# A change to a kernel

A Trainium2 kernel in Tile. Each change is traced through the code before it is run; then its result is given, and at the end why.

## The inputs

From the reference program:

~~~python
D_MODEL = 1024
BATCH = 1
SEQ = 1024
DEPTH = 2
GRID_W = 64
CTX_LEN = 256
N_MOD = 6
EPS = 1e-6
MLA_HEADS = 8
MLA_NOPE = 64
MLA_ROPE = 32
MLA_V = 64
MLA_Q_LORA = 256
MLA_KV_LORA = 128
ROPE_BASE = 10000.0
Q_BLOCK = 128
CONV_CH = 256
CONV_K = 31
HY_CH = 256
HY_ORDER = 2
HY_SHORT_K = 3
HY_EMB = 33
HY_BANDS = 16
HY_HID = 64
HY_DECAY_SLOW = 3.07
HY_DECAY_FAST = 15.35
MLA_OUT = MLA_HEADS * MLA_V
MIX_WIDTH = MLA_OUT + CONV_CH + HY_CH
OFF_KV = MLA_Q_LORA
OFF_CONV = OFF_KV + MLA_KV_LORA + MLA_ROPE
OFF_HY = OFF_CONV + 2 * CONV_CH
IN_COLS = OFF_HY + (HY_ORDER + 1) * HY_CH
N_EXPERTS = 16
EXPERT_FF = 1024
CAPACITY_FACTOR = 2
kernel_name = 'hybrid_mla_conformer_hyena_ec_block'
~~~

The reference program's inputs, by name, type and shape:

~~~text
x: float32 [1, 1024, 1024]
c: float32 [1, 1024]
ctx: float32 [1, 256, 1024]
c_ctx: float32 [1024]
mod_w: float32 [2, 1024, 6144]
mod_b: float32 [2, 6144]
norm1_g: float32 [2, 1024]
w_in: float32 [2, 1024, 1696]
q_a_g: float32 [2, 256]
w_q_b: float32 [2, 256, 768]
kv_a_g: float32 [2, 128]
w_kv_b: float32 [2, 128, 1024]
conv_dw_w: float32 [2, 31, 256]
conv_dw_b: float32 [2, 256]
conv_ln_g: float32 [2, 256]
conv_ln_b: float32 [2, 256]
hy_short_w: float32 [2, 3, 768]
hy_short_b: float32 [2, 768]
hy_w1: float32 [2, 33, 64]
hy_b1: float32 [2, 64]
hy_w2: float32 [2, 64, 64]
hy_b2: float32 [2, 64]
hy_w3: float32 [2, 64, 1024]
hy_sin_freq: float32 [2, 2, 64]
hy_decay: float32 [2, 256]
hy_skip: float32 [2, 2, 256]
group_norm_g: float32 [2, 1024]
w_out: float32 [2, 1024, 1024]
norm2_g: float32 [2, 1024]
router_w: float32 [2, 1024, 16]
w_gate: float32 [2, 16, 1024, 1024]
w_up: float32 [2, 16, 1024, 1024]
w_down: float32 [2, 16, 1024, 1024]
final_norm_g: float32 [1024]
~~~

## The kernel

This version passes the check below. Parts that the changes do not touch are left out, as marked.

~~~python
import math
from contextlib import ExitStack
import numpy as np
import concourse.bass as bass
import concourse.tile as tile
from concourse import bacc as _bacc
from concourse import mybir
from concourse.bass_utils import run_bass_kernel_spmd as _run
from concourse.masks import make_identity
F32 = mybir.dt.float32
F32R = mybir.dt.float32r
U32 = mybir.dt.uint32
AF = mybir.ActivationFunctionType
ALU = mybir.AluOpType
AX = mybir.AxisListType
EPS = 1e-6
ATT_SCALE = 96.0 ** -0.5
PADW = 15 + 1024 + 15 + 256 + 15
def _bc(ap, n):
    return bass.AP(tensor=ap.tensor, offset=ap.offset, ap=[[0, n]] + [list(x) for x in ap.ap])
class Kernel:
    def __init__(self, nc, tc, A, out, es, dbg=None):
        self.nc, self.tc, self.A, self.out, self.dbg = nc, tc, A, out, dbg or {}
        self.T, self.S, self.V, self.G = nc.tensor, nc.scalar, nc.vector, nc.gpsimd
        self.pp = None
        self.dp = es.enter_context(tc.tile_pool(name="dram", bufs=1, space=bass.MemoryType.DRAM))
        self.cp = es.enter_context(tc.tile_pool(name="const", bufs=1))
        self.n = 0
    def pool(self, es, name, bufs=2):
        return es.enter_context(self.tc.tile_pool(name=name, bufs=bufs, reuse_waits="tile"))
    def banks(self, es, **tags):
        assert sum(tags.values()) <= 8
        self.n += 1
        pool = es.enter_context(self.tc.tile_pool(name=f"psum{self.n}", bufs=1, space=bass.MemoryType.PSUM, reuse_waits="tile"))
        def ps(tag, shape=(128, 512)):
            self.n += 1
            return pool.tile(list(shape), F32, name=f"{tag}{self.n}", tag=tag, bufs=tags[tag])
        return ps
    def t(self, pool, shape, dt, tag, bufs=None):
        self.n += 1
        return pool.tile(list(shape), dt, name=f"{tag}_{self.n}", tag=tag, bufs=bufs)
    def dump(self, name, ap):
        if name in self.dbg:
            self.nc.sync.dma_start(self.dbg[name], ap)
    def hilo(self, hi, lo, src):
        self.S.activation(hi, src, AF.Copy)
        self.V.tensor_tensor(lo, src, hi.bitcast(F32), ALU.subtract)
    def mm3(self, out, ah, al, bh, bl, first, last):
        mm = self.T.matmul
        mm(out, ah, bh, start=first, stop=False, skip_group_check=True)
        mm(out, ah, bl, start=False, stop=False, skip_group_check=True)
        mm(out, al, bh, start=False, stop=last, skip_group_check=True)
    def mm(self, out, a, b, first=True, last=True):
        self.T.matmul(out, a, b, start=first, stop=last, skip_group_check=True)
    def rsqrt(self, out, ss):
        n = out.shape[-1]
        self.G.tensor_scalar(out, ss, EPS, None, ALU.add)
        self.G.tensor_tensor(out, out, self.mhalf[: out.shape[0], :n], ALU.pow)
    def consts(self):
        nc, A, cp = self.nc, self.A, self.cp
# ... lines 61 to 64 left out
        self.ones = self.t(cp, [128, 32], F32, "ones")
# ... lines 66 to 80 left out
        self.yd = [self.t(d, [8, 128, 1280], F32, f"yd{l}") for l in range(2)]
        self.xd = [self.t(d, [1280 - 256 * l, 1024], F32, f"xd{l}") for l in range(2)]
        self.hd = [self.t(d, [1280 - 256 * l, 1024], F32, f"hd{l}") for l in range(2)]
    def mod(self, l):
        nc, A = self.nc, self.A
        with ExitStack() as es:
            P = self.pool(es, f"mod{l}", 2)
            ps = self.banks(es, acc=4, row=2)
            for v in range(6):
                acc = [ps("acc") for _ in range(2)]
# ... lines 91 to 114 left out
    def sin(self, P, out, x, n):
        V = self.V
        k = self.t(P, [64, n], F32, "sk")
        MAGIC = 12582912.0
        V.tensor_scalar(k, x, 1.0 / (2 * math.pi), MAGIC, ALU.mult, ALU.add)
        V.tensor_scalar(k, k, -MAGIC, None, ALU.add)
        c1 = 6.28125
        c2 = float(_r12(np.float64(2 * math.pi - c1)))
        c3 = 2 * math.pi - c1 - c2
        V.scalar_tensor_tensor(x, k, -c1, x, ALU.mult, ALU.add)
        V.scalar_tensor_tensor(x, k, -c2, x, ALU.mult, ALU.add)
        V.scalar_tensor_tensor(x, k, -c3, x, ALU.mult, ALU.add)
        V.tensor_scalar(x, x, 3.1415925, -3.1415925, ALU.min, ALU.max)
        self.S.activation(out, x, AF.Sin)
    def filters(self, l):
        nc, A, S, V, G = self.nc, self.A, self.S, self.V, self.G
        nts = 10 if l == 0 else 8
        npos = 128 * nts
        with ExitStack() as es:
            P = self.pool(es, f"filt{l}", 1)
# ... lines 135 to 155 left out
            for k in range(2):
                K = 33 if k == 0 else 64
# ... lines 158 to 191 left out
            def spectra(lo_t, nk, gdst, units, mats, nrmp, n):
# ... lines 193 to 224 left out
                for u, (nm, ex, m, kind, unit) in enumerate(units):
                    W = self.t(P, [128, 2, nk, 128], F32R, "fw", bufs=3)
# ... lines 227 to 266 left out
    def win(self, l, M):
        nc, A, S, V, G = self.nc, self.A, self.S, self.V, self.G
        last = l == 1
        with ExitStack() as es:
            H = self.pool(es, f"hT{l}", 1)
# ... lines 272 to 276 left out
            with ExitStack() as es2:
                P = self.pool(es2, f"qkv{l}", 2)
# ... lines 279 to 289 left out
                for g0, g1 in ((0, 4), (4, 8), (8, 10)):
                    ctx = g0 == 8
                    N = 128 * (g1 - g0)
                    xs = []
                    for i in range(g0, g1):
# ... lines 295 to 305 left out
                        V.tensor_scalar(x, x, r, None, ALU.mult)
                        xs.append(x)
                    a, b = (2, 3) if ctx else (0, 1)
                    for k in range(8):
                        p = ps("t")
                        for i, x in enumerate(xs):
                            self.T.transpose(p[:, 128 * i:128 * i + 128], x.rearrange("p (f k) -> p k f", k=8)[:, k, :], self.ident)
                        sl = slice(128 * g0, 128 * g0 + N)
                        v = self.t(P, [128, 512], F32, "hv", bufs=3)
                        S.activation(hh[:, k, sl], p[:, :N], AF.Identity, bias=cols[:, b, k:k + 1], scale=cols[:, a, k:k + 1])
                        V.tensor_scalar(v[:, :N], p[:, :N], cols[:, a, k:k + 1], cols[:, b, k:k + 1], ALU.mult, ALU.add)
                        V.tensor_tensor(hl[:, k, sl], v[:, :N], hh[:, k, sl].bitcast(F32), ALU.subtract)
                    noq = ctx and last
                    c0 = 256 if noq else 0
                    tq = [None if noq and f < 2 else ps("q") for f in range(4)]
                    for i in range(g0, g1):
                        p = ps("mm")
                        for k in range(8):
                            self.mm3(p[:, c0:448], hh[:, k, 128 * i:128 * i + 128], hl[:, k, 128 * i:128 * i + 128],
                                     wh[:, k, c0:448], wl[:, k, c0:448], k == 0, k == 7)
                        st = self.t(P, [128, 2], F32, "st2", bufs=4)
                        r = self.t(P, [128, 2], F32, "rst2", bufs=4)
                        jk = self.t(P, [128, 256], F32, "junk2")
                        u = self.t(P, [128, 448], F32, "uqkv")
                        if not noq:
                            S.activation(jk, p[:, 0:256], AF.Square, scale=1.0 / 16, accum_out=st[:, 0:1])
                        S.activation(jk[:, 0:128], p[:, 256:384], AF.Square, scale=128.0 ** -0.5, accum_out=st[:, 1:2])
                        self.rsqrt(r[:, int(noq):2], st[:, int(noq):2])
                        if not noq:
                            S.activation(u[:, 0:256], p[:, 0:256], AF.Copy, scale=r[:, 0:1])
                        S.activation(u[:, 256:384], p[:, 256:384], AF.Copy, scale=r[:, 1:2])
                        if ctx:
                            V.tensor_copy(u[:, 384:416], p[:, 384:416])
# ... lines 339 to 343 left out
                        for f in range(4):
                            if tq[f] is None:
                                continue
                            w = 128 if f < 3 else 32
                            self.T.transpose(tq[f][0:w, 128 * j:128 * j + 128], u[:, 128 * f:128 * f + w], self.ident)
                    for f in range(3):
                        if tq[f] is None:
                            continue
                        dh, dl = (M["qh"][:, f, sl], M["ql"][:, f, sl]) if f < 2 else (M["kvh"][:, sl], M["kvl"][:, sl])
                        S.activation(dh, tq[f][:, :N], AF.Copy, scale=gq[:, f:f + 1])
                        V.scalar_tensor_tensor(dl, tq[f][:, :N], gq[:, f:f + 1], dh.bitcast(F32), ALU.mult, ALU.subtract)
                    self.hilo(M["krh"][64:96, sl], M["krl"][64:96, sl], tq[3][0:32, :N])
            with ExitStack() as es2:
                P = self.pool(es2, f"wfm{l}", 2)
                ps = self.banks(es2, mm=8)
                sc = self.t(P, [128, 6, 4], F32, "scols", bufs=1)
                nc.sync.dma_start(sc, A["hy_short"][l])
                pad = M["pad"]
                V.memset(pad, 0.0)
                chunks = [(0, 512), (512, 512)] + ([] if last else [(1024, 256)])
                th = None
                for m in range(10):
                    wr = self.t(P, [128, 8, 128], F32, "wfr")
                    nc.sync.dma_start(wr, A["w_fm"][l][m])
                    wh = self.t(P, [128, 8, 128], F32R, "wfh")
                    wl = self.t(P, [128, 8, 128], F32R, "wfl")
                    self.hilo(wh, wl, wr)
                    pss = []
                    for c, N in chunks:
                        p = ps("mm")
                        for k in range(8):
                            self.mm3(p[:, :N], wh[:, k, :], wl[:, k, :], hh[:, k, c:c + N], hl[:, k, c:c + N], k == 0, k == 7)
                        pss.append(p)
                    if m in (0, 2):
                        th = self.t(P, [128, 1280], F32, "th")
                        for (c, N), p in zip(chunks, pss):
                            S.activation(th[:, c:c + N], p[:, :N], AF.Tanh, scale=0.5)
                    elif m in (1, 3):
                        for (c, N), p in zip(chunks, pss):
                            o = 15 + c if c < 1024 else 30 + c
                            V.scalar_tensor_tensor(pad[:, m // 2, o:o + N], th[:, c:c + N], 1.0, p[:, :N], ALU.add, ALU.mult)
                    else:
                        h = m - 4
# ... lines 387 to 399 left out
    def conv(self, l, M, P, ps):
        nc, A, S, V, G = self.nc, self.A, self.S, self.V, self.G
        last = l == 1
        nt = 8 if last else 10
        n = 1024 if last else 1024 + 15 + 256
        w = self.t(P, [128, 2, 35], F32, "cw", bufs=1)
        nc.sync.dma_start(w, A["conv_cols"][l])
        w2 = self.t(P, [128, 2, 35], F32, "cw2", bufs=1)
        V.tensor_scalar(w2, w, 0.5, None, ALU.mult)
        pad = M["pad"]
        acc = []
        for ct in range(2):
            a = self.t(P, [128, 1295], F32, f"cacc{ct}", bufs=1)
            V.tensor_scalar(a[:, :n], pad[:, ct, 0:n], w2[:, ct, 0:1], w[:, ct, 31:32], ALU.mult, ALU.add)
            for k in range(1, 31):
                V.scalar_tensor_tensor(a[:, :n], pad[:, ct, k:k + n], w2[:, ct, k:k + 1], a[:, :n], ALU.mult, ALU.add)
            acc.append(a)
        for i in range(nt):
            o = 128 * i if i < 8 else 1039 + 128 * (i - 8)
            p = ps("p")
            for ct in range(2):
                self.T.transpose(p[:, 128 * ct:128 * ct + 128], acc[ct][:, o:o + 128], self.ident)
            bs = self.t(P, [128, 6], F32, "bs")
            mv = self.t(P, [128, 2], F32, "mv")
            r = self.t(P, [128, 1], F32, "cr")
            V.bn_stats(bs, p[:, 0:256])
            V.bn_aggr(mv, bs)
            self.rsqrt(r, mv[:, 1:2])
            xh = self.t(P, [128, 256], F32, "cxh")
            V.tensor_scalar(xh, p[:, 0:256], mv[:, 0:1], r, ALU.subtract, ALU.mult)
            pb = ps("p", (128, 2, 128))
            zz = self.t(P, [128, 2, 128], F32, "czz")
            for ct in range(2):
                self.T.transpose(pb[:, ct, :], xh[:, 128 * ct:128 * ct + 128], self.ident)
            for ct in range(2):
                S.activation(zz[:, ct, :], pb[:, ct, :], AF.Identity, bias=w2[:, ct, 33:34], scale=w2[:, ct, 32:33])
            th = self.t(P, [128, 2, 128], F32, "cth")
            y = self.t(P, [128, 2, 128], F32, "cy")
            S.activation(th, zz, AF.Tanh)
            V.scalar_tensor_tensor(y, th, 1.0, zz, ALU.add, ALU.mult)
            nc.sync.dma_start(self.yd[l][4:6, :, 128 * i:128 * i + 128].rearrange("c p t -> p c t"), y)
    def mla(self, l, M):
        nc, A, S, V, G = self.nc, self.A, self.S, self.V, self.G
        last = l == 1
        with ExitStack() as es:
            P = self.pool(es, f"mla{l}", 2)
            C = self.pool(es, f"conv{l}", 2)
            ps = self.banks(es, s=3, o=2, den=1, p=2)
            tab = self.t(P, [128, 1280], F32, "tab", bufs=1)
            nc.sync.dma_start(tab, A["k_tab"])
            seld = self.t(P, [128, 2, 128], F32, "seld", bufs=1)
            nc.sync.dma_start(seld, A["k_seld"])
            K, Q, QC = [], [], []
            for s in range(2):
                kh = self.t(P, [128, 1280], F32R, f"Kh{s}", bufs=1)
                kl = self.t(P, [128, 1280], F32R, f"Kl{s}", bufs=1)
                V.memset(kh[96:128, :].bitcast(F32), 1.0)
                V.memset(kl[96:128, :].bitcast(F32), 0.0)
                S.activation(kh[64:96, :], M["krh"][64:96, :].bitcast(F32), AF.Copy)
                S.activation(kl[64:96, :], M["krl"][64:96, :].bitcast(F32), AF.Copy)
                K.append((kh, kl))
                qh = self.t(P, [128, 1024], F32R, f"Qh{s}", bufs=1)
                ql = self.t(P, [128, 1024], F32R, f"Ql{s}", bufs=1)
                V.memset(ql[96:128, :].bitcast(F32), 0.0)
                Q.append((qh, ql))
                if not last:
                    qh = self.t(P, [128, 256], F32R, f"QCh{s}", bufs=1)
                    ql = self.t(P, [128, 256], F32R, f"QCl{s}", bufs=1)
                    V.memset(ql[96:128, :].bitcast(F32), 0.0)
                    QC.append((qh, ql))
            wr = self.t(P, [128, 512], F32, "wvr", bufs=1)
            nc.sync.dma_start(wr, A["w_v"][l])
            wh = self.t(P, [128, 512], F32R, "wvh", bufs=1)
            wl = self.t(P, [128, 512], F32R, "wvl", bufs=1)
            self.hilo(wh, wl, wr)
            Vt = self.t(P, [128, 10, 512], F32, "Vt", bufs=1)
            for i in range(10):
                p = ps("p")
                s = slice(128 * i, 128 * i + 128)
                self.mm3(p, M["kvh"][:, s], M["kvl"][:, s], wh, wl, True, True)
                S.activation(Vt[:, i, :], p, AF.Copy)
            for hp in range(4):
                wr = self.t(P, [128, 128], F32, "wkr")
                nc.sync.dma_start(wr, A["w_k"][l][hp])
                wh = self.t(P, [128, 128], F32R, "wkh")
                wl = self.t(P, [128, 128], F32R, "wkl")
                self.hilo(wh, wl, wr)
                for c, N in ((0, 512), (512, 512), (1024, 256)):
                    p = ps("p")
                    s = slice(c, c + N)
                    self.mm3(p[:, :N], wh, wl, M["kvh"][:, s], M["kvl"][:, s], True, True)
                    for j in range(2):
                        self.hilo(K[j][0][0:64, s], K[j][1][0:64, s], p[64 * j:64 * j + 64, :N])
                for j in range(2):
                    hd = 2 * hp + j
                    wr = self.t(P, [128, 2, 128], F32, "wqr")
                    nc.sync.dma_start(wr, A["w_q"][l][hd])
                    wh = self.t(P, [128, 2, 128], F32R, "wqh")
                    wl = self.t(P, [128, 2, 128], F32R, "wql")
                    self.hilo(wh, wl, wr)
                    for c, N in ((0, 512), (512, 512), (1024, 256))[: 2 if last else 3]:
                        p = ps("p")
                        s = slice(c, c + N)
                        for k in range(2):
                            self.mm3(p[:, :N], wh[:, k, :], wl[:, k, :], M["qh"][:, k, s], M["ql"][:, k, s], k == 0, k == 1)
                        tq = self.t(P, [96, 512], F32, "tq")
                        dh, dl = (Q[j][0][0:96, s], Q[j][1][0:96, s]) if c < 1024 else (QC[j][0][0:96, :], QC[j][1][0:96, :])
                        if c < 1024:
                            t2 = self.t(P, [96, 512], F32, "tq2")
                            V.tensor_tensor(tq, p[0:96, :], tab[0:96, s], ALU.mult)
                            V.tensor_tensor(t2[64:96, :], p[96:128, :], tab[96:128, s], ALU.mult)
                            G.tensor_tensor(tq[64:96, :], tq[64:96, :], t2[64:96, :], ALU.add)
                            self.hilo(dh, dl, tq)
                        else:
                            self.hilo(dh, dl, p[0:96, :N])
                self.attend(P, ps, l, hp, K, Q, Vt, seld, 1024, range(10), 0)
                if not last:
                    self.attend(P, ps, l, hp, K, QC, Vt, seld, 256, range(8, 10), 1024)
            self.conv(l, M, C, ps)
        self.dump(f"yd{l}", self.yd[l])
    def attend(self, P, ps, l, hp, K, Q, Vt, seld, nq, kts, base):
        nc, A, S, V, G = self.nc, self.A, self.S, self.V, self.G
        k0, nk = 128 * kts[0], 128 * len(kts)
        qt = nq // 128
        kch = [(c, min(512, k0 + nk - c)) for c in range(k0, k0 + nk, 512)]
        qch = [(c, min(512, nq - c)) for c in range(0, nq, 512)]
        for j in range(2):
            mx = self.t(P, [128, 8, 3], F32, "mx")
            for q in range(qt):
                for n, (c, N) in enumerate(kch):
                    p = ps("p")
                    self.mm(p[:, :N], Q[j][0][0:96, 128 * q:128 * q + 128], K[j][0][0:96, c:c + N])
                    V.tensor_reduce(mx[:, q, n:n + 1], p[:, :N], AX.X, ALU.max)
            mz = self.t(P, [128, 8, 32], F32, "mz")
            V.memset(mz, 0.0)
            m1 = self.t(P, [128, 8], F32, "m1")
            V.tensor_reduce(m1[:, :qt], mx[:, :qt, :len(kch)], AX.X, ALU.max)
            V.tensor_scalar(mz[:, :qt, 0], m1[:, :qt], -1.0, None, ALU.mult)
            for c, N in qch:
                p = ps("p")
                for q in range(c // 128, (c + N) // 128):
                    self.T.transpose(p[0:32, 128 * q - c:128 * q - c + 128], mz[:, q, :], self.ident)
                S.activation(Q[j][0][96:128, c:c + N], p[0:32, :N], AF.Copy)
        oacc = [ps("o") for _ in qch]
        den = ps("den")
        nq2 = len(qch)
        for kt in kts:
            pts = []
            for ci, (c, N) in enumerate(qch):
                for j in range(2):
                    p = ps("s")
                    s = slice(128 * kt, 128 * kt + 128)
                    self.mm3(p[:, :N], K[j][0][:, s], K[j][1][:, s], Q[j][0][:, c:c + N], Q[j][1][:, c:c + N], True, True)
                    pt = self.t(P, [128, 512], F32, "pt", bufs=8)
                    S.activation(pt[:, :N], p[:, :N], AF.Exp, scale=ATT_SCALE)
                    pts.append((ci, j, N, pt))
            f, e = kt == kts[0], kt == kts[-1]
            for ci, j, N, pt in pts:
                hd = 2 * hp + j
                self.mm(oacc[ci][64 * j:64 * j + 64, :N], Vt[:, kt, 64 * hd:64 * hd + 64], pt[:, :N], f, e)
            if (kt - kts[0]) % 2 == 0:
                prev = pts
                continue
            for (ci, j, N, pt), (_, _, _, pv) in zip(pts, prev):
                r = 32 * (nq2 * j + ci)
                sm = self.t(P, [128, 512], F32, "psum", bufs=4)
                G.tensor_tensor(sm[:, :N], pv[:, :N], pt[:, :N], ALU.add)
                self.mm(den[r:r + 32, :N], self.ones, sm[:, :N], kt == kts[1], e)
        rows = 64 * nq2
        N = qch[0][1]
        rd = self.t(P, [128, 512], F32, "rd")
        V.reciprocal(rd[:rows, :N], den[:rows, :N])
        for ci, (c, N) in enumerate(qch):
            p = ps("p")
            sd = seld[:rows, ci, :] if nq2 == 2 else self.seldc[:rows, :]
            self.mm(p[:, :N], sd, rd[:rows, :N])
            bc = self.t(P, [128, 512], F32, "bc")
            S.activation(bc[:, :N], p[:, :N], AF.Copy)
            o = self.t(P, [128, 512], F32, "ao")
            V.tensor_tensor(o[:, :N], oacc[ci][:, :N], bc[:, :N], ALU.mult)
            nc.sync.dma_start(self.yd[l][hp][:, base + c:base + c + N], o[:, :N])
    def hyena(self, l):
        nc, A, S, V, G = self.nc, self.A, self.S, self.V, self.G
        last = l == 1
        n = 1024 if last else 1280
        with ExitStack() as es:
            P = self.pool(es, f"hy{l}", 2)
            ps = self.banks(es, t=2, x=2, acc=4)
            D = {}
            for nm, k, m in (("C45", 4, 512), ("S45", 4, 512), ("C2", 2, 256), ("C4", 2, 256), ("S2", 2, 256), ("S4", 2, 256),
                             ("C2i", 2, 256), ("S2i", 2, 256)):
                d = self.t(P, [128, 2, k, m], F32R, f"d{nm}", bufs=1)
                G.dma_start(d, A[f"k_{nm}"])
                D[nm] = d
            if not last:
                dc = self.t(P, [128, 2, 6, 128], F32R, "dctx", bufs=1)
                G.dma_start(dc, A["k_dctx"])
# ... lines 597 to 599 left out
            def transposed(src, nb, tag):
                hi = self.t(P, [128, nb, 256], F32R, tag + "h", bufs=1)
                lo = self.t(P, [128, nb, 256], F32R, tag + "l", bufs=1)
                for b in range(0, nb, 2):
                    w = min(2, nb - b)
                    p = ps("t", (128, 2, 256))
                    for t in range(w):
                        for ct in range(2):
                            self.T.transpose(p[:, t, 128 * ct:128 * ct + 128], src[ct][:, 128 * (b + t):128 * (b + t) + 128], self.ident)
                    self.hilo(hi[:, b:b + w, :], lo[:, b:b + w, :], p[:, :w, :])
                return hi, lo
            def product(px, gt):
                x = px.rearrange("p (s c) -> p s c", s=2)
                m1 = self.t(P, [128, 2, 256], F32, "m1y")
                m2 = self.t(P, [128, 2, 256], F32, "m2y")
                V.tensor_tensor(m1, x, gt[:, 0:2, :], ALU.mult)
                V.tensor_tensor(m2, x[:, ::-1, :], gt[:, 2:4, :], ALU.mult)
                G.tensor_tensor(m1, m1, m2, ALU.add)
                yh = self.t(P, [128, 2, 256], F32R, "yh")
                yl = self.t(P, [128, 2, 256], F32R, "yl")
                self.hilo(yh, yl, m1)
                return yh, yl
            y = [z[:, 0, :], z[:, 1, :]]
            for o in range(2):
                sg = {"e": [], "o": [], "ee": [], "eo": [], "oe": [], "oo": []}
                for ct in range(2):
                    f = {}
                    for nm, src, h in (("e", None, 512), ("o", None, 512), ("ee", "e", 256), ("eo", "e", 256), ("oe", "o", 256), ("oo", "o", 256)):
                        s = y[ct] if src is None else f[src]
                        d = self.t(P, [128, h], F32, "f" + nm)
                        V.tensor_tensor(d, s[:, 0:h], s[:, 2 * h - 1:h - 1:-1], ALU.add if nm[-1] == "e" else ALU.subtract)
                        f[nm] = d
                        sg[nm].append(d)
                dt = {nm: transposed(sg[nm], 4 if len(nm) == 1 else 2, "t" + nm) for nm in ("ee", "oo", "eo", "oe", "o", "e")}
                def forward(p, s, Dm, j, data, nb):
                    for b in range(nb):
                        self.mm3(p[:, 256 * s:256 * s + 256], Dm[:, 0, b, 128 * j:128 * j + 128], Dm[:, 1, b, 128 * j:128 * j + 128],
                                 data[0][:, b, :], data[1][:, b, :], b == 0, b == nb - 1)
                def load_g(u, gd):
                    g = self.t(P, [128, 4, 256], F32, "gt", bufs=3)
                    nc.sync.dma_start(g, gd[u, o])
                    return g
                pe = [ps("acc") for _ in range(2)]
                oe = [ps("acc") for _ in range(2)]
# ... lines 644 to 655 left out
                EO = []
# ... lines 657 to 669 left out
                pP = [ps("acc") for _ in range(2)]
                pQ = [ps("acc") for _ in range(2)]
# ... lines 672 to 703 left out
                    pq = [ps("acc") for _ in range(2)]
# ... lines 705 to 727 left out
    def wout(self, l, R):
        nc, A, S, V, G = self.nc, self.A, self.S, self.V, self.G
        last = l == 1
        nt = 8 if last else 10
        with ExitStack() as es:
            P = self.pool(es, f"wo{l}", 2)
# ... lines 734 to 831 left out
        nc, A, S, V, G = self.nc, self.A, self.S, self.V, self.G
# ... lines 833 to 869 left out
    def moe(self, l, R):
        nc, A, S, V, G = self.nc, self.A, self.S, self.V, self.G
        last = l == 1
        with ExitStack() as es:
            P = self.pool(es, f"moe{l}", 2)
# ... lines 875 to 885 left out
            E = [dict() for _ in range(16)]
# ... lines 887 to 920 left out
            def tokens(e):
# ... lines 922 to 930 left out
                if not last:
# ... lines 932 to 935 left out
                    S.activation(d["xc"].rearrange("p a b -> p (a b)"), p[:, 0:256], AF.Copy)
            def weights(nm, e, kh):
                w = self.t(P, [128, 4, 1024], F32, "raw", bufs=4)
                nc.sync.dma_start(w, A[nm][l, e].rearrange("(p k) n -> p k n", k=8)[:, 4 * kh:4 * kh + 4, :])
                return w
            def product(w, kh, x, accs):
                for q in range(2):
                    wh = self.t(P, [128, 2, 1024], F32R, "mwh", bufs=3)
                    wl = self.t(P, [128, 2, 1024], F32R, "mwl", bufs=3)
                    for kk in range(2):
                        self.hilo(wh[:, kk], wl[:, kk], w[:, 2 * q + kk, :])
                    for kk in range(2):
                        k = 4 * kh + 2 * q + kk
                        for c in range(2):
                            d = slice(512 * c, 512 * c + 512)
                            self.mm3(accs[c], x[0][:, k, :], x[1][:, k, :], wh[:, kk, d], wl[:, kk, d], k == 0, k == 7)
            def up(e, kh):
                d = E[e]
                if kh == 0:
                    d["acc"] = [[ps("acc") for _ in range(2)] for _ in range(2)]
                d["raw"] = []
                for m, nm in enumerate(("w_gate", "w_up")):
                    w = weights(nm, e, kh)
                    d["raw"].append(w)
                    product(w, kh, d["x"], d["acc"][m])
            def up_ctx(e, kh):
                d = E[e]
                if kh == 0:
                    d["pc"] = ps("cx")
                for kk in range(4):
                    k = 4 * kh + kk
                    for m in range(2):
                        for c in range(2):
                            r = 32 * (2 * m + c)
                            self.mm(d["pc"][r:r + 32, :], d["xc"][:, k, :], d["raw"][m][:, kk, 512 * c:512 * c + 512], k == 0, k == 7)
# ... lines 971 to 977 left out
                    V.tensor_tensor(h[:, s], sg, d["acc"][1][c], ALU.mult)
# ... lines 979 to 1031 left out
            for e in range(17):
                if e < 16:
                    if e < 15:
                        fetch(e + 1)
                    up(e, 0)
                    if not last:
                        up_ctx(e, 0)
                if e > 0:
                    hidden(e - 1)
                    if not last:
                        hidden_ctx(e - 1)
                    down(e - 1)
                if e < 16:
                    up(e, 1)
                    if not last:
                        up_ctx(e, 1)
                    if e < 15:
                        tokens(e + 1)
        self.dump(f"xo{l}", self.xd[l])
    def final(self):
        nc, A, S, V, G = self.nc, self.A, self.S, self.V, self.G
        with ExitStack() as es:
            P = self.pool(es, "fin", 3)
# ... lines 1055 to 1067 left out
    def run(self, stop=None):
# ... lines 1069 to 1072 left out
        for l in range(2):
            self.mod(l)
            self.filters(l)
            with ExitStack() as es:
                MP = self.pool(es, f"mix{l}", 1)
                M = {"qh": self.t(MP, [128, 2, 1280], F32R, "qh"), "ql": self.t(MP, [128, 2, 1280], F32R, "ql"),
                     "kvh": self.t(MP, [128, 1280], F32R, "kvh"), "kvl": self.t(MP, [128, 1280], F32R, "kvl"),
                     "krh": self.t(MP, [128, 1280], F32R, "krh"), "krl": self.t(MP, [128, 1280], F32R, "krl"),
                     "pad": self.t(MP, [128, 2, PADW], F32, "pad")}
                self.win(l, M)
                if stop == f"win{l}":
                    return
                self.mla(l, M)
                if stop == f"mla{l}":
# ... lines 1087 to 1090 left out
            with ExitStack() as es:
                RP = self.pool(es, f"rt{l}", 1)
                R = {"lg": self.t(RP, [128, 10, 16], F32, "lg"), "aff": self.t(RP, [128, 10, 16], F32, "aff"),
# ... lines 1094 to 1102 left out
def _r12(a):
    m, e = np.frexp(a)
    return np.ldexp(np.rint(np.ldexp(m, 12)), e - 12).astype(np.float32)
def _parts(a):
    hi = _r12(a)
    lo = _r12(a - hi.astype(np.float64))
    return hi, lo
def _mat(a):
    t, f = a.shape
    return np.stack([p.reshape(t // 128, 128, f).transpose(1, 0, 2) for p in _parts(a)], axis=1).copy()
def _constants():
    pi = np.pi
    k = {}
    ii = np.arange
    s2 = np.zeros((128, 2), np.float32)
    s16 = np.zeros((128, 16), np.float32)
    for r in range(128):
        if r % 32 < 2:
# ... lines 1121 to 1123 left out
    k["k_sel2"], k["k_sel16"] = s2, s16
    sd = np.zeros((128, 2, 128), np.float32)
    sdc = np.zeros((128, 128), np.float32)
    for j in range(2):
        for c in range(2):
# ... lines 1129 to 1131 left out
    k["k_iota"] = np.tile(ii(1, 129, dtype=np.float32), (128, 1))
    k["k_tid"] = ii(1280, dtype=np.float32).reshape(10, 128).T.copy()
    k["k_half"] = np.repeat(ii(2, dtype=np.float32), 32)[:, None].copy()
    row, col = np.repeat(ii(16, dtype=np.float32), 64), np.tile(ii(64, dtype=np.float32), 16)
    inv = np.float32(10000.0) ** (-ii(0, 16, 2, dtype=np.float32) / np.float32(16))
    ang = np.stack([row[:, None] * inv, col[:, None] * inv], axis=1).astype(np.float32)
    cos, sin = np.cos(ang), np.sin(ang)
    cr = np.stack([cos, cos], axis=2).reshape(1024, 32)
    sr = np.stack([-sin, sin], axis=2).reshape(1024, 32)
    tab = np.zeros((128, 1280), np.float32)
    tab[0:96] = 1
    tab[64:96, :1024] = cr.T
    tab[96:128, :1024] = sr.T
    k["k_tab"] = tab
    k["k_ropek"] = np.stack([x.reshape(8, 128, 32).transpose(1, 0, 2) for x in (cr, sr)], axis=1).copy()
    zs, ts = [], []
    for n in (1024, 256):
        f32 = np.float32
        t = np.linspace(0.0, 1.0, n, dtype=f32)
        w = (f32(2.0 * math.pi) * ii(n, dtype=f32) / f32(n)).astype(f32)
# ... lines 1152 to 1155 left out
        pos = np.concatenate([a, np.where(a == 0, n // 2, n - a)])
        zs.append(z[pos].T)
        ts.append(-t[pos].reshape(n // 128, 128).T)
    k["k_zT"] = np.concatenate(zs, axis=1).copy()
    k["k_tneg"] = np.concatenate(ts, axis=1).copy()
    def filt(n, blocks, k2):
# ... lines 1162 to 1167 left out
        for kk in even + odd + [k2]:
            outs.append(cosm(kk))
        for kk in even:
            outs.append(sinm(kk))
        for kk in odd:
            m = sinm(kk)
            m[0] = -np.where(((kk - 1) // 2) % 2 == 0, 1.0, -1.0)
            outs.append(m)
        return np.stack([_mat(m) for m in outs])
    even = [4 * ii(128), 4 * (128 + ii(128)), 4 * ii(128) + 2, 4 * (128 + ii(128)) + 2]
# ... lines 1178 to 1184 left out
    k["k_filtc"] = filt(256, (even, odd), k2)
    er = np.zeros((2, 3, 128), np.float32)
    er[0, 0], er[0, 1], er[0, 2] = 1, -1, 1
    er[1, 0] = er[1, 2] = np.where(ii(128) % 2 == 0, 1, -1)
    er[1, 2, 0] = 1
    k["k_er"] = er
    def dct(h):
        t, m = ii(h)[:, None], ii(h)[None]
        c4 = np.cos(pi * (((2 * t + 1) * (2 * m + 1)) % (8 * h)) / (4 * h))
        s4 = np.sin(pi * (((2 * t + 1) * (2 * m + 1)) % (8 * h)) / (4 * h))
        c2 = np.cos(pi * (((2 * t + 1) * m) % (4 * h)) / (2 * h))
        mm = np.where(m == 0, h, m)
        s2 = np.sin(pi * (((2 * t + 1) * mm) % (4 * h)) / (2 * h))
        c2i, s2i = c2.T.copy(), s2.T.copy()
        c2i[0] *= 0.5
        s2i[0] *= 0.5
        return c4, s4, c2, s2, c2i, s2i
# ... lines 1202 to 1204 left out
    for nm, m in (("C4", c4), ("S4", s4), ("C2", c2), ("S2", s2), ("C2i", c2i), ("S2i", s2i)):
# ... lines 1206 to 1209 left out
_SWAP = np.concatenate([np.concatenate([ii + 8 + np.arange(8), ii + np.arange(8)]) for ii in (0, 16)])
def arrays(**I):
    I = {k: np.ascontiguousarray(np.asarray(v)) for k, v in I.items()}
    L = 2
# ... lines 1214 to 1219 left out
    kr = 384
# ... lines 1221 to 1242 left out
def kernel(**inputs):
    a = arrays(**inputs)
    nc = _bacc.Bacc("TRN2", target_bir_lowering=False, num_devices=1)
    A = {n: nc.dram_tensor(f"in_{n}_dram", v.shape, mybir.dt.from_np(v.dtype), kind="ExternalInput").ap()
         for n, v in a.items()}
    out = nc.dram_tensor("out_0_dram", (1, 1024, 1024), F32, kind="ExternalOutput").ap()
    with tile.TileContext(nc) as tc, ExitStack() as es:
        Kernel(nc, tc, A, out.rearrange("b t f -> (b t) f"), es).run()
    r = _run(nc, [{f"in_{n}_dram": v for n, v in a.items()}], core_ids=[0])
    return r.results[0]["out_0_dram"]
~~~

## The check

Each version is built for the chip and then run in the instruction-level simulator with its race detector on. The run must end, and the outputs must be finite and agree with the reference within bounds. A version can fail by a data race, a semaphore race, a deadlock, NaN or inf, wrong values, a read of memory that it has not written, or a refusal by the build. The simulator fills memory that was never written with NaN and refuses most reads of bytes that still belong to an earlier tile. Tile gives a tile its slot at its first write; tiles of one tag take their slots in the order in which the code first writes them, while other ready work may be reordered; a deadlock over slots is found when the kernel is built.

## Change 1, to the kernel above

~~~diff
--- before.py
+++ after.py
@@ -352,7 +352,8 @@
                         dh, dl = (M["qh"][:, f, sl], M["ql"][:, f, sl]) if f < 2 else (M["kvh"][:, sl], M["kvl"][:, sl])
                         S.activation(dh, tq[f][:, :N], AF.Copy, scale=gq[:, f:f + 1])
                         V.scalar_tensor_tensor(dl, tq[f][:, :N], gq[:, f:f + 1], dh.bitcast(F32), ALU.mult, ALU.subtract)
-                    self.hilo(M["krh"][64:96, sl], M["krl"][64:96, sl], tq[3][0:32, :N])
+                    S.activation(M["kr"][64:96, sl], tq[3][0:32, :N], AF.Copy)
+                    V.tensor_tensor(M["kr"][96:128, sl], tq[3][0:32, :N], M["kr"][64:96, sl].bitcast(F32), ALU.subtract)
             with ExitStack() as es2:
                 P = self.pool(es2, f"wfm{l}", 2)
                 ps = self.banks(es2, mm=8)
@@ -407,13 +408,15 @@
         w2 = self.t(P, [128, 2, 35], F32, "cw2", bufs=1)
         V.tensor_scalar(w2, w, 0.5, None, ALU.mult)
         pad = M["pad"]
-        acc = []
+        acc = [self.t(P, [128, 1295], F32, f"cacc{ct}", bufs=1) for ct in range(2)]
         for ct in range(2):
-            a = self.t(P, [128, 1295], F32, f"cacc{ct}", bufs=1)
-            V.tensor_scalar(a[:, :n], pad[:, ct, 0:n], w2[:, ct, 0:1], w[:, ct, 31:32], ALU.mult, ALU.add)
-            for k in range(1, 31):
-                V.scalar_tensor_tensor(a[:, :n], pad[:, ct, k:k + n], w2[:, ct, k:k + 1], a[:, :n], ALU.mult, ALU.add)
-            acc.append(a)
+            a = acc[ct]
+            for k in range(31):
+                if k == 0:
+                    V.tensor_scalar(a[:, :n], pad[:, ct, 0:n], w2[:, ct, 0:1], w[:, ct, 31:32], ALU.mult, ALU.add)
+                else:
+                    V.scalar_tensor_tensor(a[:, :n], pad[:, ct, k:k + n], w2[:, ct, k:k + 1], a[:, :n], ALU.mult, ALU.add)
+                yield
         for i in range(nt):
             o = 128 * i if i < 8 else 1039 + 128 * (i - 8)
             p = ps("p")
@@ -425,7 +428,7 @@
             V.bn_stats(bs, p[:, 0:256])
             V.bn_aggr(mv, bs)
             self.rsqrt(r, mv[:, 1:2])
-            xh = self.t(P, [128, 256], F32, "cxh")
+            xh = self.t(P, [128, 256], F32, "cxh", bufs=1)
             V.tensor_scalar(xh, p[:, 0:256], mv[:, 0:1], r, ALU.subtract, ALU.mult)
             pb = ps("p", (128, 2, 128))
             zz = self.t(P, [128, 2, 128], F32, "czz")
@@ -433,96 +436,115 @@
                 self.T.transpose(pb[:, ct, :], xh[:, 128 * ct:128 * ct + 128], self.ident)
             for ct in range(2):
                 S.activation(zz[:, ct, :], pb[:, ct, :], AF.Identity, bias=w2[:, ct, 33:34], scale=w2[:, ct, 32:33])
-            th = self.t(P, [128, 2, 128], F32, "cth")
-            y = self.t(P, [128, 2, 128], F32, "cy")
+            th = self.t(P, [128, 2, 128], F32, "cth", bufs=1)
             S.activation(th, zz, AF.Tanh)
-            V.scalar_tensor_tensor(y, th, 1.0, zz, ALU.add, ALU.mult)
-            nc.sync.dma_start(self.yd[l][4:6, :, 128 * i:128 * i + 128].rearrange("c p t -> p c t"), y)
+            V.scalar_tensor_tensor(zz, th, 1.0, zz, ALU.add, ALU.mult)
+            nc.sync.dma_start(self.yd[l][4:6, :, 128 * i:128 * i + 128].rearrange("c p t -> p c t"), zz)
+            yield
     def mla(self, l, M):
         nc, A, S, V, G = self.nc, self.A, self.S, self.V, self.G
         last = l == 1
         with ExitStack() as es:
+            C = self.pool(es, f"conv{l}", 2)
             P = self.pool(es, f"mla{l}", 2)
-            C = self.pool(es, f"conv{l}", 2)
             ps = self.banks(es, s=3, o=2, den=1, p=2)
-            tab = self.t(P, [128, 1280], F32, "tab", bufs=1)
+            tab = self.t(P, [128, 1024], F32, "tab", bufs=1)
             nc.sync.dma_start(tab, A["k_tab"])
             seld = self.t(P, [128, 2, 128], F32, "seld", bufs=1)
             nc.sync.dma_start(seld, A["k_seld"])
-            K, Q, QC = [], [], []
+            D = []
             for s in range(2):
-                kh = self.t(P, [128, 1280], F32R, f"Kh{s}", bufs=1)
-                kl = self.t(P, [128, 1280], F32R, f"Kl{s}", bufs=1)
-                V.memset(kh[96:128, :].bitcast(F32), 1.0)
-                V.memset(kl[96:128, :].bitcast(F32), 0.0)
-                S.activation(kh[64:96, :], M["krh"][64:96, :].bitcast(F32), AF.Copy)
-                S.activation(kl[64:96, :], M["krl"][64:96, :].bitcast(F32), AF.Copy)
-                K.append((kh, kl))
-                qh = self.t(P, [128, 1024], F32R, f"Qh{s}", bufs=1)
-                ql = self.t(P, [128, 1024], F32R, f"Ql{s}", bufs=1)
-                V.memset(ql[96:128, :].bitcast(F32), 0.0)
-                Q.append((qh, ql))
-                if not last:
-                    qh = self.t(P, [128, 256], F32R, f"QCh{s}", bufs=1)
-                    ql = self.t(P, [128, 256], F32R, f"QCl{s}", bufs=1)
-                    V.memset(ql[96:128, :].bitcast(F32), 0.0)
-                    QC.append((qh, ql))
-            wr = self.t(P, [128, 512], F32, "wvr", bufs=1)
+                d = {"K": [], "Q": [], "QC": []}
+                for j in range(2):
+                    kh = self.t(P, [128, 1280], F32R, f"Kh{s}{j}", bufs=1)
+                    kl = self.t(P, [128, 1280], F32R, f"Kl{s}{j}", bufs=1)
+                    G.memset(kh[96:128, :].bitcast(F32), 1.0)
+                    G.memset(kl[96:128, :].bitcast(F32), 0.0)
+                    S.activation(kh[64:96, :], M["kr"][64:96, :].bitcast(F32), AF.Copy)
+                    S.activation(kl[64:96, :], M["kr"][96:128, :].bitcast(F32), AF.Copy)
+                    d["K"].append((kh, kl))
+                    for nm, n in (("Q", 1024), ("QC", 256)):
+                        if nm == "QC" and last:
+                            continue
+                        u = "" if nm == "QC" else s
+                        if nm == "QC" and s == 1:
+                            d["QC"].append(D[0]["QC"][j])
+                            continue
+                        qh = self.t(P, [128, n], F32R, f"{nm}h{u}{j}", bufs=1)
+                        ql = self.t(P, [128, n], F32R, f"{nm}l{u}{j}", bufs=1)
+                        G.memset(ql[96:128, :].bitcast(F32), 0.0)
+                        d[nm].append((qh, ql))
+                D.append(d)
+            Vt = self.t(P, [128, 10, 512], F32, "Vt", bufs=1)
+            wr = self.t(P, [128, 512], F32, "pt", bufs=8)
             nc.sync.dma_start(wr, A["w_v"][l])
-            wh = self.t(P, [128, 512], F32R, "wvh", bufs=1)
-            wl = self.t(P, [128, 512], F32R, "wvl", bufs=1)
+            wh = self.t(P, [128, 512], F32R, "pt", bufs=8)
+            wl = self.t(P, [128, 512], F32R, "pt", bufs=8)
             self.hilo(wh, wl, wr)
-            Vt = self.t(P, [128, 10, 512], F32, "Vt", bufs=1)
+            conv = self.conv(l, M, C, ps)
+            self.prepare(P, ps, l, 0, M, D[0], tab)
             for i in range(10):
                 p = ps("p")
                 s = slice(128 * i, 128 * i + 128)
                 self.mm3(p, M["kvh"][:, s], M["kvl"][:, s], wh, wl, True, True)
                 S.activation(Vt[:, i, :], p, AF.Copy)
             for hp in range(4):
-                wr = self.t(P, [128, 128], F32, "wkr")
-                nc.sync.dma_start(wr, A["w_k"][l][hp])
-                wh = self.t(P, [128, 128], F32R, "wkh")
-                wl = self.t(P, [128, 128], F32R, "wkl")
-                self.hilo(wh, wl, wr)
-                for c, N in ((0, 512), (512, 512), (1024, 256)):
-                    p = ps("p")
-                    s = slice(c, c + N)
-                    self.mm3(p[:, :N], wh, wl, M["kvh"][:, s], M["kvl"][:, s], True, True)
-                    for j in range(2):
-                        self.hilo(K[j][0][0:64, s], K[j][1][0:64, s], p[64 * j:64 * j + 64, :N])
-                for j in range(2):
-                    hd = 2 * hp + j
-                    wr = self.t(P, [128, 2, 128], F32, "wqr")
-                    nc.sync.dma_start(wr, A["w_q"][l][hd])
-                    wh = self.t(P, [128, 2, 128], F32R, "wqh")
-                    wl = self.t(P, [128, 2, 128], F32R, "wql")
-                    self.hilo(wh, wl, wr)
-                    for c, N in ((0, 512), (512, 512), (1024, 256))[: 2 if last else 3]:
-                        p = ps("p")
-                        s = slice(c, c + N)
-                        for k in range(2):
-                            self.mm3(p[:, :N], wh[:, k, :], wl[:, k, :], M["qh"][:, k, s], M["ql"][:, k, s], k == 0, k == 1)
-                        tq = self.t(P, [96, 512], F32, "tq")
-                        dh, dl = (Q[j][0][0:96, s], Q[j][1][0:96, s]) if c < 1024 else (QC[j][0][0:96, :], QC[j][1][0:96, :])
-                        if c < 1024:
-                            t2 = self.t(P, [96, 512], F32, "tq2")
-                            V.tensor_tensor(tq, p[0:96, :], tab[0:96, s], ALU.mult)
-                            V.tensor_tensor(t2[64:96, :], p[96:128, :], tab[96:128, s], ALU.mult)
-                            G.tensor_tensor(tq[64:96, :], tq[64:96, :], t2[64:96, :], ALU.add)
-                            self.hilo(dh, dl, tq)
-                        else:
-                            self.hilo(dh, dl, p[0:96, :N])
-                self.attend(P, ps, l, hp, K, Q, Vt, seld, 1024, range(10), 0)
+                if hp < 3:
+                    self.prepare(P, ps, l, hp + 1, M, D[(hp + 1) % 2], tab)
+                    for _ in range(21):
+                        next(conv, None)
+                else:
+                    for _ in conv:
+                        pass
+                d = D[hp % 2]
                 if not last:
-                    self.attend(P, ps, l, hp, K, QC, Vt, seld, 256, range(8, 10), 1024)
-            self.conv(l, M, C, ps)
+                    self.attend(P, ps, l, hp, d["K"], d["QC"], Vt, seld, 256, range(8, 10), 1024)
+                self.attend(P, ps, l, hp, d["K"], d["Q"], Vt, seld, 1024, range(10), 0)
         self.dump(f"yd{l}", self.yd[l])
-    def attend(self, P, ps, l, hp, K, Q, Vt, seld, nq, kts, base):
+    def prepare(self, P, ps, l, hp, M, d, tab):
         nc, A, S, V, G = self.nc, self.A, self.S, self.V, self.G
-        k0, nk = 128 * kts[0], 128 * len(kts)
+        last = l == 1
+        K, Q, QC = d["K"], d["Q"], d["QC"]
+        wr = self.t(P, [128, 128], F32, "wkr", bufs=1)
+        nc.sync.dma_start(wr, A["w_k"][l][hp])
+        wh = self.t(P, [128, 128], F32R, "wkh")
+        wl = self.t(P, [128, 128], F32R, "wkl")
+        self.hilo(wh, wl, wr)
+        for c, N in ((0, 512), (512, 512), (1024, 256)):
+            p = ps("p")
+            s = slice(c, c + N)
+            self.mm3(p[:, :N], wh, wl, M["kvh"][:, s], M["kvl"][:, s], True, True)
+            for j in range(2):
+                self.hilo(K[j][0][0:64, s], K[j][1][0:64, s], p[64 * j:64 * j + 64, :N])
+        for j in range(2):
+            hd = 2 * hp + j
+            wr = self.t(P, [128, 2, 128], F32, "wqr", bufs=1)
+            nc.sync.dma_start(wr, A["w_q"][l][hd])
+            wh = self.t(P, [128, 2, 128], F32R, "wqh")
+            wl = self.t(P, [128, 2, 128], F32R, "wql")
+            self.hilo(wh, wl, wr)
+            for c, N in ((0, 512), (512, 512), (1024, 256))[: 2 if last else 3]:
+                p = ps("p")
+                s = slice(c, c + N)
+                for k in range(2):
+                    self.mm3(p[:, :N], wh[:, k, :], wl[:, k, :], M["qh"][:, k, s], M["ql"][:, k, s], k == 0, k == 1)
+                dh, dl = (Q[j][0][0:96, s], Q[j][1][0:96, s]) if c < 1024 else (QC[j][0][0:96, :], QC[j][1][0:96, :])
+                if c < 1024:
+                    tq = self.t(P, [96, 512], F32, "tq")
+                    t2 = self.t(P, [96, 512], F32, "tq2", bufs=1)
+                    V.tensor_tensor(tq, p[0:96, :], tab[0:96, s], ALU.mult)
+                    V.tensor_tensor(t2[64:96, :], p[96:128, :], tab[96:128, s], ALU.mult)
+                    G.tensor_tensor(tq[64:96, :], tq[64:96, :], t2[64:96, :], ALU.add)
+                    self.hilo(dh, dl, tq)
+                else:
+                    self.hilo(dh, dl, p[0:96, :N])
+        if not last:
+            self.largest(P, ps, K, QC, 256, 1024, 256)
+        self.largest(P, ps, K, Q, 1024, 0, 1280)
+    def largest(self, P, ps, K, Q, nq, k0, nk):
+        V = self.V
         qt = nq // 128
         kch = [(c, min(512, k0 + nk - c)) for c in range(k0, k0 + nk, 512)]
-        qch = [(c, min(512, nq - c)) for c in range(0, nq, 512)]
         for j in range(2):
             mx = self.t(P, [128, 8, 3], F32, "mx")
             for q in range(qt):
@@ -530,16 +552,20 @@
                     p = ps("p")
                     self.mm(p[:, :N], Q[j][0][0:96, 128 * q:128 * q + 128], K[j][0][0:96, c:c + N])
                     V.tensor_reduce(mx[:, q, n:n + 1], p[:, :N], AX.X, ALU.max)
-            mz = self.t(P, [128, 8, 32], F32, "mz")
+            mz = self.t(P, [128, 8, 32], F32, "mz", bufs=1)
             V.memset(mz, 0.0)
             m1 = self.t(P, [128, 8], F32, "m1")
             V.tensor_reduce(m1[:, :qt], mx[:, :qt, :len(kch)], AX.X, ALU.max)
             V.tensor_scalar(mz[:, :qt, 0], m1[:, :qt], -1.0, None, ALU.mult)
-            for c, N in qch:
+            for c in range(0, nq, 512):
+                N = min(512, nq - c)
                 p = ps("p")
                 for q in range(c // 128, (c + N) // 128):
                     self.T.transpose(p[0:32, 128 * q - c:128 * q - c + 128], mz[:, q, :], self.ident)
-                S.activation(Q[j][0][96:128, c:c + N], p[0:32, :N], AF.Copy)
+                self.S.activation(Q[j][0][96:128, c:c + N], p[0:32, :N], AF.Copy)
+    def attend(self, P, ps, l, hp, K, Q, Vt, seld, nq, kts, base):
+        nc, A, S, V, G = self.nc, self.A, self.S, self.V, self.G
+        qch = [(c, min(512, nq - c)) for c in range(0, nq, 512)]
         oacc = [ps("o") for _ in qch]
         den = ps("den")
         nq2 = len(qch)
@@ -562,20 +588,20 @@
                 continue
             for (ci, j, N, pt), (_, _, _, pv) in zip(pts, prev):
                 r = 32 * (nq2 * j + ci)
-                sm = self.t(P, [128, 512], F32, "psum", bufs=4)
+                sm = self.t(P, [128, 512], F32, "psum", bufs=3)
                 G.tensor_tensor(sm[:, :N], pv[:, :N], pt[:, :N], ALU.add)
                 self.mm(den[r:r + 32, :N], self.ones, sm[:, :N], kt == kts[1], e)
         rows = 64 * nq2
         N = qch[0][1]
-        rd = self.t(P, [128, 512], F32, "rd")
+        rd = self.t(P, [128, 512], F32, "rd", bufs=1)
         V.reciprocal(rd[:rows, :N], den[:rows, :N])
         for ci, (c, N) in enumerate(qch):
             p = ps("p")
             sd = seld[:rows, ci, :] if nq2 == 2 else self.seldc[:rows, :]
             self.mm(p[:, :N], sd, rd[:rows, :N])
-            bc = self.t(P, [128, 512], F32, "bc")
+            bc = self.t(P, [128, 512], F32, "bc", bufs=1)
             S.activation(bc[:, :N], p[:, :N], AF.Copy)
-            o = self.t(P, [128, 512], F32, "ao")
+            o = self.t(P, [128, 512], F32, "ao", bufs=1)
             V.tensor_tensor(o[:, :N], oacc[ci][:, :N], bc[:, :N], ALU.mult)
             nc.sync.dma_start(self.yd[l][hp][:, base + c:base + c + N], o[:, :N])
     def hyena(self, l):
@@ -1077,7 +1103,7 @@
                 MP = self.pool(es, f"mix{l}", 1)
                 M = {"qh": self.t(MP, [128, 2, 1280], F32R, "qh"), "ql": self.t(MP, [128, 2, 1280], F32R, "ql"),
                      "kvh": self.t(MP, [128, 1280], F32R, "kvh"), "kvl": self.t(MP, [128, 1280], F32R, "kvl"),
-                     "krh": self.t(MP, [128, 1280], F32R, "krh"), "krl": self.t(MP, [128, 1280], F32R, "krl"),
+                     "kr": self.t(MP, [128, 1280], F32R, "kr"),
                      "pad": self.t(MP, [128, 2, PADW], F32, "pad")}
                 self.win(l, M)
                 if stop == f"win{l}":
@@ -1138,10 +1164,9 @@
     cos, sin = np.cos(ang), np.sin(ang)
     cr = np.stack([cos, cos], axis=2).reshape(1024, 32)
     sr = np.stack([-sin, sin], axis=2).reshape(1024, 32)
-    tab = np.zeros((128, 1280), np.float32)
-    tab[0:96] = 1
-    tab[64:96, :1024] = cr.T
-    tab[96:128, :1024] = sr.T
+    tab = np.ones((128, 1024), np.float32)
+    tab[64:96] = cr.T
+    tab[96:128] = sr.T
     k["k_tab"] = tab
     k["k_ropek"] = np.stack([x.reshape(8, 128, 32).transpose(1, 0, 2) for x in (cr, sr)], axis=1).copy()
     zs, ts = [], []
~~~

### Trace

1. The diff, in order.
   - `win`: `krh`/`krl` become `kr`, hi in partitions 64:96, lo in 96:128.
   - `conv`: becomes a generator. The two `cacc` tiles come first, `cxh` and `cth` get one slot, `cy` is gone and `zz` is updated in place.
   - `mla`: pools C and P swap and `tab` is 1024 wide. K and Q get two sets in `D`, QC has one set, memsets move to G, and the V weights use tag `pt`.
   - `mla` loop: `prepare(hp + 1)`, 21 conv steps, then both attends, context first.
   - `prepare` and `largest`: split out of the loop and of `attend`. `wkr`, `wqr`, `tq2` and `mz` get one slot.
   - `attend`: loses the maxima. `psum` has 3 slots; `rd`, `bc` and `ao` have 1.
   - `run`: allocates `kr`. `_constants`: `tab` is [128,1024].

2. `kr`. `V.tensor_tensor(M["kr"][96:128, sl], tq[3][0:32, :N], M["kr"][64:96, sl].bitcast(F32), ...)` has one PSUM input and one SBUF input, so it breaks neither the one-PSUM-input rule nor the rule on two SBUF inputs in different quadrants. Are all columns written before `mla` reads 0:1280? Groups (0,4), (4,8), (8,10) cover 0:512, 512:1024, 1024:1280, and `tq[3]` is never None, even with `noq`. `kh` reads 64:96 and `kl` reads 96:128, the halves as written. Nothing is unwritten.

3. Conv stepping. `conv = self.conv(...)` runs nothing until `next`. Taps give 2 × 31 = 62 yields. hp 0, 1 and 2 take 63 steps, so step 63 does token tile i = 0, after both accumulators are complete. At hp 3, `for _ in conv` runs tiles 1..9 (1..7 in the last layer). The largest slice is 1039 + 128 + 128 = 1295 = n. Every tile is done before the pools close.

4. Conv slots. Can `cxh` with one slot block? Its readers are two transposes into `pb`, and the next `xh` is written in a later iteration. `th` is read once by V. `zz` is read and rewritten at equal positions by one V instruction, then read by the DMA; its two slots recur two tiles later. Each iteration needs one `p` and one `pb` from tag `p`, with no yield between them, so no outside tile is caught in the middle. This order has no cycle.

5. Tag `pt`. `wr`, `wh`, `wl` take three of 8 slots of 2048 B. Their last readers are `hilo` and the ten V matmuls, all written before the first `attend`. In a main attend, 4 tiles per kt over kt 0 and 1 fill 8 slots; at kt 2 the kt 0 tiles have been read by the oacc matmuls and by the `sm` adds emitted at kt 1. `psum` tiles each serve one matmul, so three slots suffice. `rd`, `bc` and `ao` have all their readers before the next write. PSUM is still 3+2+1+2 = 8 banks; the context attend uses one `o`, the main one two.

6. Space, bytes per partition.
   - Pool P: tab 4096, seld 1024, K 8 × 5120 = 40960, Q 8 × 4096 = 32768, QC 4096, Vt 20480, wk 2560, wq 5120, tq 4096, tq2 2048, mx/mz/m1 about 1280, pt 16384, psum 6144, rd/bc/ao 6144. That makes about 147200.
   - Pool C: 560 + 10360 + 72 + 1024 + 2048 + 1024, about 15088.
   - M: 20480 + 10240 + 5120 + 10600 = 46440.

   The sum is about 208728 against roughly 208 KiB = 212992 usable, by the Trainium skill's SBUF page. About 4264 B remain for the const pool, whose tiles are largely in left-out lines. The printed ones, such as the identity (512), `ones` (128) and `seldc` (512), are small. A refusal for space is possible but not shown.

7. `tab`. Host array and tile are both [128,1024]. `prepare` indexes it only for c < 1024, with rows 0:64 equal to 1, 64:96 cosine and 96:128 sine. The context branch uses `p[0:96, :N]` without it. Correct. The G memsets target SBUF only.

8. K and Q double sets. `prepare(0)` fills D[0]. At hp 0, `prepare(1)` fills D[1] and the attend reads D[0]. At hp 1, `prepare(2)` refills D[0] after hp 0's attends, and attend reads D[1]. At hp 3 nothing is prepared and D[1], filled with pair 3 at hp 2, is read. K and Q hold the right pair at each attend, their row 96 included, which `largest` writes into the same `Q[j][0]`.

9. QC. Does it follow the same alternation? Set 1 executes `d["QC"].append(D[0]["QC"][j])`, so both sets hold the same tiles, tagged `QCh0`, `QCl0`, `QCh1`, `QCl1`. Trips in layer 0:
   - Before the loop: `prepare(0)` writes QC with pair 0 queries and the negated maxima of pair 0.
   - hp 0: `prepare(P, ps, l, hp + 1, M, D[1], tab)` reaches `self.hilo(dh, dl, p[0:96, :N])` with `QC[j]` as target, writing the queries of heads 2 and 3. `largest(P, ps, K, QC, 256, 1024, 256)` rewrites partitions 96:128. Only then comes `attend(..., d["K"], d["QC"], ..., 256, range(8, 10), 1024)` with d = D[0].
   - That attend multiplies pair 0's keys by pair 1's queries, and sums pair 0's values.
   - hp 1: queries of pair 2 against keys of pair 1. hp 2: pair 3 against pair 2.
   - hp 3: no further prepare, so pair 3 is matched with pair 3, correct.

10. Could Tile's ordering rescue this? Dependencies follow program order: the second write to QC precedes the attend's read in the code, and the read is a read-after-write on the second write. Pair 0's QC is overwritten once its own `largest` has read it. Placing the context attend before the main attend does not place it before `prepare`. The result is deterministic, with no race, and all bytes are written.

11. Does it reach the output? `attend` with base 1024 writes `self.yd[0][hp][:, 1024:1280]` for hp 0, 1, 2: six of eight heads of the context tokens in layer 0. Layer 1 projects keys and values for its context group (g0 = 8, `noq` skips only queries), and its attends run over `range(10)`, kt 8 and 9 included. So the wrong context state enters the returned tokens. The route through `wout` and `moe` is partly left out, but `x` for context tokens in layer 1 comes from that layer.

12. Finite or not? The shift is another pair's maximum, so exponents can exceed zero, scaled by 96^-0.5. Scores of ordinary size stay far below overflow, and the denominator stays positive. The softmax is renormalised, so the error comes from the wrong queries, not from the shift. Finite wrong values are expected.

13. Weighing. Step 9's fault is certain on every schedule, in layer 0 only. The space sum of step 6 is tight with an unseen remainder and would come first if it failed; it ranks as a possibility. A tolerance loose enough to hide damped context errors is the other doubt. The forecast is a finished run with values that disagree with the reference.

Verdict before the run: it gives wrong values (chance of passing: 7 in 100).

### Result

The version produced NaN or inf.

~~~text
NonfiniteError: dt.float32@s745_3595_set:[[512, 128], [1, 256]]_acted has 2 nonfinite elements, 0.006103515625%
~~~

## Trying a fix

Step 9 found the pairing fault. The `_acted` tensor in the message, 128 partitions of 256 elements at row step 512, fits context `pt`: foreign queries minus another pair's maximum overflow `AF.Exp` in 2 elements. The context attend must precede `prepare(hp + 1)`; a second QC set costs 4096 bytes.

~~~diff
--- before.py
+++ after.py
@@ -490,4 +490,7 @@
                 S.activation(Vt[:, i, :], p, AF.Copy)
             for hp in range(4):
+                d = D[hp % 2]
+                if not last:
+                    self.attend(P, ps, l, hp, d["K"], d["QC"], Vt, seld, 256, range(8, 10), 1024)
                 if hp < 3:
                     self.prepare(P, ps, l, hp + 1, M, D[(hp + 1) % 2], tab)
@@ -497,7 +500,4 @@
                     for _ in conv:
                         pass
-                d = D[hp % 2]
-                if not last:
-                    self.attend(P, ps, l, hp, d["K"], d["QC"], Vt, seld, 256, range(8, 10), 1024)
                 self.attend(P, ps, l, hp, d["K"], d["Q"], Vt, seld, 1024, range(10), 0)
         self.dump(f"yd{l}", self.yd[l])
~~~

Each context attend now reads QC while it holds pair hp, and the next `prepare` must wait for those reads before it overwrites the tiles. Preparation still stands before the main attend, so the change's overlap is kept. No tile is added, so space is as in the build that already ran. The tag order changes for `p`, `o` and `den`, but each attend finishes with its tiles before the next needs them. A second, hidden numerical fault is the main doubt. Chance of passing: 90 in 100.

The patched version passed the check.

The run confirms that reading QC before the next refill removes the non-finite values and lets the outputs agree with the reference; the patched version was not run on a chip. It cures the fault. Both hunks form one move and were not tested apart. Given up is the placing of `prepare(hp + 1)` and the conv steps ahead of the context attend; they still precede the main attend. No other printed place needs mending. One sentence before the run was too wide: the move changes the order of the tiles of tag `p` only, since `prepare` and the conv steps use neither `o` nor `den`, and the attends keep their order.

## Why change 1 failed

The rule comes from the code: one buffer holds one pair, and a softmax shift protects only the operands it was computed from. The queries and the shift in QC must be read before the next pair's `prepare` overwrites them. fp32 exp overflows past about 88.7, which is a raw excess of about 869 before `ATT_SCALE` multiplies it. The original kernel filled QC and attended within one trip, with the maxima computed inside `attend`. A chip would be harmed too, since the program itself pairs the wrong operands; not run.

The trace in hindsight. Steps 9 and 10 reached the cause. Step 12 went wrong: "Scores of ordinary size stay far below overflow" and "The softmax is renormalised, so the error comes from the wrong queries, not from the shift." The score size was assumed, with no bound worked out. Renormalising applies the reciprocal of `den` only after `pt` has been formed, so it cannot undo an infinity in `AF.Exp`. The code shows no clamp before `AF.Exp`: the shift carried by `mz` is the only guard, and `largest` computes it from the new pair's K while the attend uses the other set's. NaN or inf is met before any comparison with the reference. The size of the scores is not printed, but three mismatched trips over many rows made an unbounded exponent a risk to weigh.

Step 6's doubt about space is answered by the result: the build went through. Its sum of 208728 B recounts correctly, and the patched version keeps the same tiles. Step 13 again ranked wrong values first.

To carry over. When software pipelining doubles some buffers and leaves one shared, check that every reader of what the shared one holds precedes the refill that replaces it. If it holds a softmax shift, check whether the mismatched shift still bounds the exponent before forecasting finite values.
